# A change to a kernel

A Trainium2 kernel in raw Bass. Each change is traced through the code before it is run; then its result is given, and at the end why.

## The inputs

From the reference program:

~~~python
D_MODEL = 2048
BATCH = 1
SEQ = 256
DEPTH = 1
HEAD_DIM = 128
MIX_WIDTH = D_MODEL
NSA_HEADS = MIX_WIDTH // 2 // HEAD_DIM
NSA_KV_GROUPS = 2
NSA_HPG = NSA_HEADS // NSA_KV_GROUPS
MOBA_HEADS = MIX_WIDTH // 2 // HEAD_DIM
CMP_LEN = 32
CMP_STRIDE = 16
CMP_HIDDEN = HEAD_DIM
SEL_LEN = 64
SEL_TOPK = 16
WINDOW = 512
MOBA_BLOCK = 256
MOBA_TOPK = 3
D_FF = 4 * D_MODEL
ROPE_THETA = 10000.0
EPS = 1e-6
NSA_Q_CHUNK = 64
MOBA_Q_CHUNK = 16
NSA_Q_W = NSA_HEADS * HEAD_DIM
NSA_KV_W = NSA_KV_GROUPS * HEAD_DIM
NSA_GATE_W = 3 * NSA_HEADS
MOBA_W = MOBA_HEADS * HEAD_DIM
IN_WIDTHS = (NSA_Q_W,) + (NSA_KV_W,) * 6 + (NSA_GATE_W, MOBA_W, MOBA_W, MOBA_W)
IN_COLS = sum(IN_WIDTHS)
CHUNK = 64
Q_BLOCK = 128
SB_HEAD_DIM = 128
SB_WIDTH = D_MODEL // 4
SB_HEADS = SB_WIDTH // SB_HEAD_DIM
FOX_HEAD_DIM = 128
FOX_WIDTH = D_MODEL // 4
FOX_HEADS = FOX_WIDTH // FOX_HEAD_DIM
RWKV_HEAD_DIM = 64
RWKV_WIDTH = D_MODEL // 2
RWKV_HEADS = RWKV_WIDTH // RWKV_HEAD_DIM
DECAY_LORA = 64
def setup_inputs(seed=0):
    out = dict(first_inputs(seed))
    for name, value in second_inputs(seed + 1).items():
        if name != "x":
            out[name + "_2"] = value
    return out
def setup_inputs(seed=0):
    import zlib
    import numpy as np
    out = dict(_drawn_inputs(seed))
    spreads = {}
    factors = {'pre_norm_mix': 2.926,
     'cmp_k_pos': 8.0,
     'pre_norm_ffn': 2.689,
     'post_norm_ffn': 2.793,
     'rwkv_a0_2': 2.833,
     'rwkv_k_k_2': 47.485,
     'rwkv_ln_w_2': 2.933,
     'rwkv_ln_b_2': 32.023,
     'cmp_v_pos': 8.0}
    for name, (base, spread) in spreads.items():
        noise = np.random.default_rng([zlib.crc32(name.encode()), seed]).standard_normal(out[name].shape)
        drawn = base * np.exp(spread * noise) if base else spread * noise
        out[name] = __import__('jax').numpy.asarray(drawn.astype(out[name].dtype))
    for name, factor in factors.items():
        out[name] = (out[name] * factor).astype(out[name].dtype)
    return out
~~~

## The kernel

This version passes the check below. Parts that the changes do not touch are left out, as marked.

~~~python
from contextlib import ExitStack
import numpy as np
import concourse.bass as bass
from concourse import mybir
F32 = mybir.dt.float32
F32R = mybir.dt.float32r
ACT = mybir.ActivationFunctionType
ALU = mybir.AluOpType
AX = mybir.AxisListType
P = 128
D = 2048
T = 256
KT = D // P
TT = T // P
DH = 128
D_FF = 4 * D
HT = D_FF // 2 // P
EPS = 1e-6
SCALE = DH ** -0.5
NEG = -1e30
STEP_K = 4
GC = 512
GT = GC // P
RAW, SPLIT = 4, 2
SIDE = 5
CMP_LEN, CMP_STRIDE = 32, 16
NCMP = (T - CMP_LEN) // CMP_STRIDE + 1
NSA_H, GROUPS = 8, 2
QN, KC, VC, KS, VS, KW, VW, QM, KM, VM = 0, 8, 10, 12, 14, 16, 18, 20, 28, 36
PROJ1 = 44
GATES = 3 * NSA_H
SBQ, SBK, SBV, FXQ, FXK, FXV, RR, RK, RV, SPEC = 0, 4, 8, 12, 16, 20, 24, 32, 40, 48
PROJ2 = 52
RW = 1024
RT_ = RW // P
CHUNK = 64
LEVELS = [1, 2, 4, 8, 16, 32]
RHEAD = 64
RJ = 2
RTURNS = RT_ // RJ
RHEADS = 2 * RJ
HALVES = slice(0, RHEADS), slice(RHEADS, 2 * RHEADS)
MATS = RHEADS * TT
GN_EPS = 64e-5
FORGET_H, GATE_RANK = 4, 160
DECAY = float(np.exp(-0.5))
MU_R, MU_K, MU_V, W0, A0, K_K, K_A, R_K, LN_W, LN_B = range(10)
RWKV_LINKS = 34
class Layers:
    def __init__(self, layers):
        self.at = {}
        t = lin = ada = g = 0
        for name, kind, groups, spg in layers:
            self.at[name] = dict(kind=kind, groups=groups, spg=spg, t0=t, l0=lin, a0=ada, g0=g)
            assert t % RAW == 0
            n = groups * spg
            t += n * (kind != "side")
            if kind == "lin":
                lin += n
                g += groups
            else:
                ada += n
        self.order = [x[0] for x in layers]
    def __getitem__(self, name):
        return self.at[name]
    def unroll(self, name):
        L = self.at[name]
        return 1 if L["kind"] == "ada" else max(2, RAW // L["spg"])
def first_consts():
# ... lines 70 to 80 left out
    return np.concatenate([rot, np.tile(cos, (2, 1)), np.tile(sin, (2, 1)), seen.reshape(P, -1),
                           ((1 - seen) * np.float32(NEG)).reshape(P, -1)], axis=1)
def common_consts():
    i = np.arange(P)
    causal = np.where(i[None, :] <= i[:, None], 0, NEG).astype(np.float32)
    return np.concatenate([np.eye(P, dtype=np.float32), np.ones((P, P), np.float32), np.zeros((P, P), np.float32),
                           causal, np.full((P, 1), EPS, np.float32)], axis=1)
def second_consts():
    i = np.arange(P)
    strict = np.where(i[None, :] < i[:, None], 0, NEG).astype(np.float32)
    same_head = (i[:, None] // RHEAD == i[None, :] // RHEAD).astype(np.float32) / np.float32(RHEAD)
    same = i[:, None] // CHUNK == i[None, :] // CHUNK
    before = same & (i[:, None] < i[None, :])
    upto = same & (i[:, None] <= i[None, :])
    levels = [(i[:, None] // (2 * b) == i[None, :] // (2 * b)) & (i[:, None] // b % 2 == 0) & (i[None, :] // b % 2 == 1)
              for b in LEVELS]
    reset = np.tile((np.arange(T) % CHUNK != 0), (P, 1))
    return np.concatenate([np.zeros((P, P)), strict, same_head, before, upto, *levels, reset], axis=1).astype(np.float32)
VECS = ["pre_norm_mix", "post_norm_mix", "pre_norm_ffn", "post_norm_ffn",
        "norm_mix_pre_2", "norm_mix_post_2", "norm_mlp_pre_2", "norm_mlp_post_2"]
def build_program(nc, a):
    layers = [("ada_a", "ada", 8, 4), ("w_in", "lin", PROJ1 // GT, 4), ("ada_w", "side", SIDE, 4),
              ("ada_b", "ada", 16 - SIDE, 4), ("w_o", "lin", 4, 4),
              ("up_0", "lin", 8, 4), ("down_0", "lin", 4, 8), ("up_1", "lin", 8, 4), ("down_1", "lin", 4, 8),
              ("w_in2", "lin", PROJ2 // GT, 4), ("gates2", "lin", 12, 4), ("branch", "lin", 4, 4), ("w_out2", "lin", 4, 4),
              ("up2_0", "lin", 8, 4), ("down2_0", "lin", 4, 8), ("up2_1", "lin", 8, 4), ("down2_1", "lin", 4, 8)]
    L = Layers(layers)
    def matrix(ap):
        return ap.rearrange("(k p) n -> p k n", p=P)
    w_ada, w_up, w_down = matrix(a["w_ada"]), matrix(a["w_up"]), matrix(a["w_down"])
    w_up2, w_down2 = matrix(a["w_mlp_up_2"]), matrix(a["w_mlp_down_2"])
    weights = {"ada_a": (w_ada, 0, 0), "ada_b": (w_ada, 0, (8 + SIDE) * GC), "w_in": (matrix(a["w_in"]), 0, 0),
               "w_o": (matrix(a["w_o"]), 0, 0), "up_0": (w_up, 0, 0), "up_1": (w_up, 0, D_FF // 2),
               "down_0": (w_down, 0, 0), "down_1": (w_down, HT, 0),
# ... lines 115 to 118 left out
    def at(name, shape, dt, offset):
        return nc.alloc_sbuf_tensor_at(name, shape, dt, offset=offset)
    def new(name, shape, dt=F32):
        off = top[0]
        n = 4 * int(np.prod(shape[1:]))
        top[0] = (off + n + 31) // 32 * 32
        return at(name, shape, dt, off)
# ... lines 126 to 196 left out
    side = at("side", [P, 4, STEP_K, GC], F32, R0 + 44 * K1)
    side_acc = at("side_acc", [P, 2, GC], F32, R0 + 78 * K1)
# ... lines 199 to 226 left out
    def ring(name, shape):
        off = rtop[0]
        rtop[0] += 4 * int(np.prod(shape[1:]))
        assert rtop[0] <= RING0 + 64 * K1
        return at(name, shape, F32, off)
# ... lines 232 to 234 left out
    AR = [ring(f"AR{h}", [P, RJ, TT, 2, P]) for h in range(2)]
# ... lines 236 to 248 left out
    ps = nc.alloc_psum_tensor("ps", [P, 8, 512], F32)
    def flat(ap):
        return ap.rearrange("p a b -> p (a b)")
    def bank2(b):
        return flat(ps[:, b:b + 2, :])
    with ExitStack() as ctx:
        def sem(name):
            return ctx.enter_context(nc.semaphore(name))
        raw_in = [sem(f"raw_in{s}") for s in range(RAW)]
        wh_ready, wl_ready, step_done = sem("wh_ready"), sem("wl_ready"), sem("step_done")
        ada_sum, ada_rows, evacuated = sem("ada_sum"), sem("ada_rows"), sem("evacuated")
        consts_in, x_in, c1_in = sem("consts_in"), sem("x_in"), sem("c1_in")
        side_in = [sem(f"side_in{n}") for n in range(4)]
        csig_ready, mod_ready = sem("csig_ready"), sem("mod_ready")
        sq_ready, ssum_ready, std_ready = sem("sq_ready"), sem("ssum_ready"), sem("std_ready")
# ... lines 264 to 304 left out
        NB = 4
        UB = 16
        XB = 2
        class Chain:
            def __init__(self, eng, s):
                self.eng, self.s, self.n, self.off = eng, s, 0, 0
            def __call__(self, ins):
                self.n += 1
                ins.then_inc(self.s, 1)
                self.eng.wait_ge(self.s, self.off + self.n)
        def over_groups(eng, name, first, body):
            U, n = L.unroll(name), L[name]["groups"]
            for r in range(first):
                body(0, r)
            turns = (n - first) // U
            if turns > 1:
                with eng.Fori(0, turns) as i:
                    for r in range(U):
                        body(i, first + r)
            elif turns:
                for r in range(U):
                    body(0, first + r)
            for r in range(n - first - turns * U):
                body(turns, first + r)
        def raw_loads(name, i, r, s):
            l, U = L[name], L.unroll(name)
            j = r * l["spg"] + s
            return j % RAW, 16 * (l["t0"] // RAW + j // RAW + 1) + i * (16 * U * l["spg"] // RAW)
        def lin(name, i, r, s=0):
            l, U = L[name], L.unroll(name)
            return l["l0"] + r * l["spg"] + s + i * (U * l["spg"])
        def grp(name, i, r):
            return L[name]["g0"] + r + i * L.unroll(name)
        def done(name):
            l = L[name]
            return SPLIT + l["l0"] + l["groups"] * l["spg"]
        def emptied(name):
            return 2 + L[name]["g0"] + L[name]["groups"]
        def acc(name, r):
            return 2 * ((L[name]["g0"] + r) % 2)
        subs = []
        for g in range(GROUPS):
            q = QN + 4 * g
            subs += [("full", q, [KS + g] * 4, [0 + g] * 4, 1, True, False),
                     ("full", q, [KW + g] * 4, [2 + g] * 4, 2, False, False),
                     ("cmp", q, g, None, 0, False, True)]
        for m in range(2):
            subs.append(("full", QM + 4 * m, [KM + 4 * m + h for h in range(4)], [4 + 4 * m + h for h in range(4)],
                         None, True, True))
        out_of = [g for g, n in ((0, 3), (1, 3), (2, 1), (3, 1)) for _ in range(n)]
        NSUB = len(subs)
        ADA_BEFORE, ADA_BESIDE = (1, 1), (2, 1, 1, 1, 1, 1, 1, 1)
        assert len(ADA_BESIDE) == NSUB and sum(ADA_BEFORE + ADA_BESIDE) == 16 - SIDE
        rope_pairs = [QN, QN + 2, QN + 4, QN + 6, KC, KS, KW] + list(range(QM, VM, 2))
        v_pairs = [VS, VW] + list(range(VM, PROJ1, 2))
        up_groups_before = {}
        seen_up = 0
        for name in L.order:
            if name.startswith("up"):
                up_groups_before[name] = L[name]["g0"] - seen_up
                seen_up += L[name]["groups"]
        block = ctx.enter_context(nc.Block())
        @block.sync
        def _(sp):
            sp.dma_start(cvec[:, :], a["c"]).then_inc(consts_in, 16)
            sp.dma_start(common[:, :], a["common"]).then_inc(consts_in, 16)
            sp.dma_start(vecs[:, :, :], a["vecs"]).then_inc(consts_in, 16)
            sp.dma_start(b_ada[:, :, :], a["b_ada"]).then_inc(consts_in, 16)
            sp.dma_start(x_f[:, :, :], matrix(a["x"])).then_inc(x_in, 16)
            def stream(name):
                l, U = L[name], L.unroll(name)
                w, k0, n0 = weights[name]
                def body(i, r):
                    for s in range(l["spg"]):
                        slot, _ = raw_loads(name, i, r, s)
                        if l["kind"] == "ada":
                            sp.wait_ge(ada_sum, STEP_K * (l["a0"] + r * 4 + s + 1) + i * (STEP_K * 4))
                        else:
                            sp.wait_ge(wl_ready, lin(name, i, r, s) + 1)
                        sp.dma_start(raw[:, slot, :, :],
                                     w[:, k0 + s * STEP_K:k0 + (s + 1) * STEP_K, bass.ds(n0 + r * GC + i * (U * GC), GC)]
                                     ).then_inc(raw_in[slot], 16)
                        if name == "w_in" and r == 1:
                            side_g = L["ada_a"]["groups"]
                            sp.wait_ge(ada_sum, STEP_K * (4 * side_g + s + 1) + i * (4 * STEP_K))
                            sp.dma_start(side[:, s, :, :], w_ada[:, s * STEP_K:(s + 1) * STEP_K,
                                                                 bass.ds(side_g * GC + i * GC, GC)]).then_inc(side_in[s], 16)
                if l["kind"] == "ada":
                    if l["l0"]:
                        sp.wait_ge(wl_ready, RAW + l["l0"])
                elif l["a0"]:
                    sp.wait_ge(ada_sum, STEP_K * (RAW + l["a0"]))
                over_groups(sp, name, 0, body)
            stream("ada_a")
            sp.dma_start(c1[:, :], a["c1"]).then_inc(c1_in, 16)
            sp.dma_start(gw[:, :, :], matrix(a["w_gate"])).then_inc(gw_in, 16)
            stream("w_in")
            for name in ("ada_b", "w_o", "up_0", "down_0", "up_1", "down_1"):
                stream(name)
            sp.wait_ge(roped, len(rope_pairs))
            sp.wait_ge(oL_ready, 4)
            sp.dma_start(c2[:, :], a["c2"]).then_inc(c2_in, 16)
            sp.dma_start(rwv[:, :], a["rwv"]).then_inc(c2_in, 16)
            stream("w_in2")
            sp.wait_ge(y_ready, 4 * (XB + 1))
            sp.dma_start(a["out"].rearrange("(p r) t -> p (r t)", p=P), x[:, :, :].rearrange("p a f -> p (a f)")).then_inc(x_out, 16)
            sp.wait_ge(zeroed, 1)
            with sp.Fori(0, RTURNS) as i:
                sp.wait_ge(lora_done, 1 + 3 * i)
                for part, src in ((slice(0, 64), "rwkv_w_up_2"), (slice(64, P), "rwkv_a_up_2")):
                    sp.dma_start(lw[part, 0, :], a[src][:, bass.ds(i * (RJ * P), RJ * P)]).then_inc(lw_in, 16)
                sp.dma_start(lw[:, 1, :], a["rwkv_g_up_2"][0:P, bass.ds(i * (RJ * P), RJ * P)]).then_inc(lw_in, 16)
                sp.dma_start(lw[96:P, 2, :], a["rwkv_g_up_2"][P:P + 32, bass.ds(i * (RJ * P), RJ * P)]).then_inc(lw_in, 16)
            sp.wait_ge(turn_done, RTURNS + 1)
            sp.wait_ge(x_out, 16)
            stream("gates2")
            sp.dma_start(x[:, :, :].rearrange("p a f -> p (a f)"), a["out"].rearrange("(p r) t -> p (r t)", p=P)).then_inc(x_back, 16)
            wa, wb, wc = (matrix(a[f"w_branch_{n}_2"]) for n in "abc")
            def branch_loads(i, r):
                for s, (w, k) in enumerate(((wa, 0), (wb, 0), (wc, 0), (wc, STEP_K))):
                    slot, _ = raw_loads("branch", i, r, s)
                    sp.wait_ge(wl_ready, lin("branch", i, r, s) + 1)
                    sp.dma_start(raw[:, slot, :, :], w[:, k:k + STEP_K, bass.ds(r * GC + i * (2 * GC), GC)]
                                 ).then_inc(raw_in[slot], 16)
            over_groups(sp, "branch", 0, branch_loads)
            for name in ("w_out2", "up2_0", "down2_0", "up2_1", "down2_1"):
                stream(name)
# ... lines 432 to 436 left out
        def _(act):
            act.sem_inc(gstd_ready, 1)
            chain = Chain(act, act_chain)
            def split(name, i, r, s):
                slot, count = raw_loads(name, i, r, s)
                act.wait_ge(raw_in[slot], count)
                act.wait_ge(step_done, lin(name, i, r, s) + 1)
                nc.scalar.activation(wH[:, s % SPLIT if L[name]["spg"] > 1 else r % SPLIT, :, :], raw[:, slot, :, :],
                                     ACT.Copy).then_inc(wh_ready, 1)
            def last_group(name, evac):
                n, U = L[name]["groups"], L.unroll(name)
                i = (n - 2) // U
                evac(name, i, n - 1 - i * U)
            def layer(name, evac=None, done=0, when=1, before=None, rows=None):
                spg = L[name]["spg"]
                def body(i, r):
                    peeled = isinstance(i, int) and i == 0 and r == 0
                    for s in range(spg):
                        if not (peeled and s < done):
                            split(name, i, r, s)
                        if rows and peeled and s == min(5, spg - 1):
                            take_rows(*rows)
                        if before and peeled and s == min(1, spg - 1):
                            last_group(*before)
                        if evac and s == min(when, spg - 1) and not peeled:
                            evac(name, i, r - 1)
                over_groups(act, name, 1, body)
            def copy_to(dst, func=ACT.Copy):
                def evac(name, i, r):
                    act.wait_ge(step_done, SPLIT + lin(name, i, r, L[name]["spg"] - 1) + 1)
                    nc.scalar.activation(flat(dst[:, bass.ds(GT * r + i * (GT * L.unroll(name)), GT), :]),
                                         bank2(acc(name, r)), func).then_inc(evacuated, 1)
                return evac
            def square_relu(name, i, r):
                act.wait_ge(step_done, SPLIT + lin(name, i, r, L[name]["spg"] - 1) + 1)
                g = grp(name, i, r) - up_groups_before[name] + 1
                act.wait_ge(hidL_ready, g)
                nc.scalar.activation(hid[:, :], bank2(acc(name, r)), ACT.Relu).then_inc(evacuated, 1)
                act.wait_ge(evacuated, 2 + grp(name, i, r) + 1)
                nc.scalar.activation(hid[:, :], hid[:, :], ACT.Square).then_inc(sqr_ready, 1)
                act.wait_ge(sqr_ready, g)
                nc.scalar.activation(flat(hidH[:, bass.ds(GT * r + i * (GT * L.unroll(name)), GT), :]), hid[:, :],
                                     ACT.Copy).then_inc(hidH_ready, 1)
            def squares(n, c, src, dst):
                nc.scalar.activation(flat(dst[:, :, :]), flat(src[:, GT * c:GT * (c + 1), :]), ACT.Square).then_inc(sq_ready, 1)
            def out_tokens(name, i, r):
                act.wait_ge(step_done, SPLIT + lin(name, i, r, L[name]["spg"] - 1) + 1)
                nc.scalar.activation(o[:, :, bass.ds(GC * r + i * (GC * L.unroll(name)), GC)], ps[:, acc(name, r):acc(name, r) + 2, :],
                                     ACT.Copy).then_inc(evacuated, 1)
            def token_squares(name, i, r):
                act.wait_ge(step_done, SPLIT + lin(name, i, r, L[name]["spg"] - 1) + 1)
                c = r + i * L.unroll(name)
                for t in range(TT):
                    ins = nc.scalar.activation(sqo[:, t, :], ps[:, acc(name, r) + t, :], ACT.Square, accum_out=ssq[:, t, c:c + 1])
                ins.then_inc(ssq_done, 1)
            def sum_squares(name, i, r):
                act.wait_ge(evacuated, 2 + grp(name, i, r) + 1)
                c = r + i * L.unroll(name)
                for t in range(TT):
                    ins = nc.scalar.activation(sqo[:, t, :], o[:, t, GC * c:GC * (c + 1)], ACT.Square, accum_out=ssq[:, t, c:c + 1])
                ins.then_inc(ssq_done, 1)
            def take_rows(m, dst):
                act.wait_ge(rows_done, m + 1)
                nc.scalar.activation(dst[:, :], ps[:, 4:8, :].rearrange("p a b -> p (a b)"), ACT.Copy).then_inc(rows_ready, 1)
            def root(n):
                act.wait_ge(ssum_ready, 4 * (n + 1))
                nc.scalar.activation(std[:, :], ps[:, 4, 0:T], ACT.Sqrt, bias=eps, scale=1.0 / D).then_inc(std_ready, 1)
            def pre_norm(n):
                act.wait_ge(x_in, 16)
                for c in range(KT // GT):
                    squares(n, c, x_f, sq[:, GT * c:GT * (c + 1), :])
                root(n)
            def inputs_high(m, shift=None):
                for c in range(KT // GT):
                    act.wait_ge(y_ready, 4 * m + c + 1)
                    if shift is None:
                        ins = nc.scalar.activation(flat(actH[:, GT * c:GT * (c + 1), :]), flat(sq[:, GT * c:GT * (c + 1), :]), ACT.Copy)
                    else:
                        for k in range(GT * c, GT * (c + 1)):
                            ins = nc.scalar.activation(actH[:, k, :], sq[:, k, :], ACT.Identity, bias=mod[:, shift, k:k + 1])
                    ins.then_inc(h_ready, 1)
            def token_root(m):
                act.wait_ge(var_ready, m + 1)
                nc.scalar.activation(rms[:, 0, :], rms[:, 1, :], ACT.Sqrt, bias=eps, scale=1.0 / D).then_inc(std1_ready, 1)
            def between(m, name, last):
                split(name, 0, 0, 0)
                last_group(*last)
                token_root(m)
                split(name, 0, 0, 1)
                for t in range(TT):
                    act.wait_ge(x_ready, 2 * m + t + 1)
                    chain(nc.scalar.activation(sqx[:, t, :], x[:, t, :], ACT.Square, accum_out=rms[:, 2, t:t + 1]))
                    nc.scalar.activation(rms[:, 3, t:t + 1], rms[:, 2, t:t + 1], ACT.Sqrt, bias=eps, scale=1.0 / D
                                         ).then_inc(std2_ready, 1)
# ... lines 531 to 533 left out
            for n in range(2 * (KT // GT)):
                t, c = n // (KT // GT), n % (KT // GT)
                act.wait_ge(xT_done, n + 1)
                nc.scalar.activation(x[:, t, c * GC:(c + 1) * GC], ps[:, 5 + n % 2, :], ACT.Copy).then_inc(xT_out, 1)
            for s in range(2):
                split("w_in", 0, 0, s)
# ... lines 540 to 579 left out
            def take_pT(b):
                act.wait_ge(pT_done, 2 * b + 1)
                if b:
                    act.wait_ge(pv_done, b)
                if subs[b][0] == "cmp":
                    nc.scalar.activation(flat(pcT[:, :, :]), flat(ps[0:NCMP, 4:6, :]), ACT.Copy).then_inc(pT_ready, 2)
                    return
                nc.scalar.activation(flat(pT0[:, :, :]), bank2(4), ACT.Copy).then_inc(pT_ready, 1)
                act.wait_ge(pT_done, 2 * b + 2)
                nc.scalar.activation(flat(pT1[:, :, :]), ps[:, 1, :], ACT.Copy).then_inc(pT_ready, 1)
# ... lines 590 to 606 left out
                def wait(s, per, j):
                    act.wait_ge(s, j + ahead * per + i * per)
# ... lines 609 to 628 left out
            def rwkv_turn(i, more):
                def wait(s, per, j):
                    act.wait_ge(s, j + i * per)
# ... lines 632 to 666 left out
                wait(yc_out, 1, 1)
                nc.scalar.activation(flat(yH[:, bass.ds(2 * 4 + i * RJ, RJ), :]), flat(yb[:, :, :]), ACT.Copy).then_inc(ycH_ready, 1)
            between(1, "w_in2", ("down_1", sum_squares))
            inputs_high(XB)
# ... lines 671 to 700 left out
            def take_t2(b):
                act.wait_ge(t2_done, 2 * b + 1)
                if b:
                    act.wait_ge(o2_done, b)
                nc.scalar.activation(flat(qT0[:, :, :]), bank2(4), ACT.Copy).then_inc(t2_ready, 1)
                act.wait_ge(t2_done, 2 * b + 2)
                nc.scalar.activation(flat(qT1[:, :, :]), ps[:, 1, :], ACT.Copy).then_inc(t2_ready, 1)
                act.wait_ge(o2_done, b + 1)
                nc.scalar.activation(flat(yH[:, 4 * b:4 * b + 4, :]), bank2(6), ACT.Copy).then_inc(y2H_ready, 1)
# ... lines 710 to 724 left out
            def mix_high(name, i, r):
                act.wait_ge(mix_ready, 1 + r + i * 2)
                nc.scalar.activation(flat(actH[:, bass.ds(GT * r + i * (2 * GT), GT), :]), mix[:, :], ACT.Copy
                                     ).then_inc(mixH_ready, 1)
# ... lines 729 to 743 left out
        def _(dve):
# ... lines 745 to 749 left out
            def split(name, i, r, s):
                slot, _ = raw_loads(name, i, r, s)
                l = lin(name, i, r, s)
                b = s % SPLIT if L[name]["spg"] > 1 else r % SPLIT
                dve.wait_ge(wh_ready, l + 1)
                dve.wait_ge(step_done, l + 1)
                nc.vector.tensor_tensor(wL[:, b, :, :], raw[:, slot, :, :], wH[:, b, :, :].bitcast(F32),
                                        ALU.subtract).then_inc(wl_ready, 1)
            def last_group(name, evac):
                n, U = L[name]["groups"], L.unroll(name)
                i = (n - 2) // U
                evac(name, i, n - 1 - i * U)
            def layer(name, evac=None, done=0, beside=None, before=None, rows=None, late=None):
                spg = L[name]["spg"]
                def body(i, r):
                    peeled = isinstance(i, int) and i == 0 and r == 0
                    for s in range(spg):
# ... lines 767 to 779 left out
            def diagonals(coefficient, dst):
                for c in range(KT // GT):
                    ins = nc.vector.tensor_tensor(dst[:, GT * c:GT * (c + 1), :], ident.unsqueeze(1).to_broadcast([P, GT, P]),
                                                  coef[:, coefficient, GT * c:GT * (c + 1)].unsqueeze(2).to_broadcast([P, GT, P]),
                                                  ALU.mult)
                ins.then_inc(diag_ready, 1)
            def add_tokens(name, i, r):
                dve.wait_ge(step_done, SPLIT + lin(name, i, r, L[name]["spg"] - 1) + 1)
                c = r + i * L.unroll(name)
                d = o[:, :, GC * c:GC * (c + 1)]
                nc.vector.tensor_tensor(d, ps[:, acc(name, r):acc(name, r) + 2, :], d, ALU.add).then_inc(evacuated, 1)
            def scale_tokens(m):
                def evac(name, i, r):
                    c = r + i * L.unroll(name)
                    dve.wait_ge(rows_ready, m + 1)
                    dve.wait_ge(ssq_done, 4 * m + c + 1)
                    d = o[:, :, GC * c:GC * (c + 1)]
                    of_row = (rows_b if m % 2 else rows_a)[:, GC * c:GC * (c + 1)].unsqueeze(1).to_broadcast([P, TT, GC])
                    if m % 2:
                        nc.vector.tensor_tensor(d, d, of_row, ALU.mult).then_inc(o_scaled, 1)
                    else:
                        nc.vector.tensor_tensor(d, ps[:, acc(name, r):acc(name, r) + 2, :], of_row, ALU.mult).then_inc(evacuated, 1)
                return evac
            def hidden_low(name, i, r):
                dve.wait_ge(hidH_ready, grp(name, i, r) - up_groups_before[name] + 1)
                at_ = bass.ds(GT * r + i * (GT * L.unroll(name)), GT)
                nc.vector.tensor_tensor(flat(hidL[:, at_, :]), hid[:, :], flat(hidH[:, at_, :]).bitcast(F32),
                                        ALU.subtract).then_inc(hidL_ready, 1)
            def rstd(n):
                dve.wait_ge(std_ready, n + 1)
                link(nc.vector.reciprocal(std[:, :], std[:, :]))
            def tiles(c):
                return range(GT * c, GT * (c + 1))
            def token_scale(m):
                dve.wait_ge(ssq_done, 4 * (m + 1))
                nc.vector.tensor_reduce(rms[:, 1, :], ssq[:, :, :], AX.X, ALU.add).then_inc(var_ready, 1)
                dve.wait_ge(std1_ready, m + 1)
                link(nc.vector.reciprocal(rms[:, 0, :], rms[:, 0, :]))
            def residual(m):
                token_scale(m)
                if m == XB:
                    dve.wait_ge(x_back, 16)
                for t in range(TT):
                    nc.vector.scalar_tensor_tensor(x[:, t, :], o[:, t, :], rms[:, 0, t:t + 1], x[:, t, :], ALU.mult, ALU.add
                                                   ).then_inc(x_ready, 1)
                for t in range(TT):
                    dve.wait_ge(std2_ready, 2 * m + t + 1)
                    link(nc.vector.reciprocal(rms[:, 3, t:t + 1], rms[:, 3, t:t + 1]))
                    nc.vector.tensor_scalar(z_t[:, t, :], x[:, t, :], rms[:, 3, t:t + 1], None, ALU.mult).then_inc(z_ready, 1)
# ... lines 829 to 856 left out
                            part = slice(GT * (c - 1), GT * c)
                            ins = nc.vector.tensor_tensor(flat(actL[:, part, :]), flat(sq[:, part, :]),
                                                          flat(actH[:, part, :]).bitcast(F32), ALU.subtract)
                        else:
                            for k in tiles(c - 1):
                                ins = nc.vector.scalar_tensor_tensor(actL[:, k, :], sq[:, k, :], mod[:, shift, k:k + 1],
                                                                     actH[:, k, :].bitcast(F32), ALU.add, ALU.subtract)
                        ins.then_inc(act_ready, 1)
            def first_splits(name):
                for s in range(2):
                    split(name, 0, 0, s)
            def ada_step(g, s_, w, sums, i=0, per=0):
                for k in range(STEP_K):
                    n = s_ * STEP_K + k
                    if n < 2:
                        ins = nc.vector.tensor_scalar(sums[:, n % 2, :], w[:, k, :], csig[:, n:n + 1], None, ALU.mult)
                    else:
                        dve.wait_ge(ada_sum, STEP_K * RAW + 4 * STEP_K * g + n - 1 + i * (4 * STEP_K * per))
                        ins = nc.vector.scalar_tensor_tensor(sums[:, n % 2, :], w[:, k, :], csig[:, n:n + 1], sums[:, n % 2, :],
                                                             ALU.mult, ALU.add)
                    ins.then_inc(ada_sum, 1)
            def ada(g, i=0, per=0):
                dve.wait_ge(ada_rows, g + 1 + i * per)
                for s_ in range(4):
                    dve.wait_ge(raw_in[s_], ada_raw(g) + i * (16 * per))
                    ada_step(g, s_, raw[:, s_, :, :], ada_acc[:, g % 2, :, :], i, per)
            def beside_w_in(i, r, s):
                s_ = 4 * (r - 1) + s - 2
                if not 0 <= s_ < 4:
                    return
                g = L["ada_a"]["groups"]
                if s_ == 0:
                    dve.wait_ge(ada_rows, 2 + g + i)
                dve.wait_ge(side_in[s_], 16 + i * 16)
                ada_step(g, s_, side[:, s_, :, :], side_acc, i, 1)
            def ada_raw(g):
                n, m = L["ada_a"]["groups"], L["ada_a"]["groups"] + SIDE
                return 16 * (L["ada_a"]["t0"] // RAW + 1 + g) if g < n else 16 * (L["ada_b"]["t0"] // RAW + 1 + g - m)
            dve.wait_ge(csig_ready, 1)
            link(nc.vector.tensor_tensor(csig[:, :], csig[:, :], cvec[:, :], ALU.mult))
            with dve.Fori(0, L["ada_a"]["groups"] // 2) as i:
                for r in range(2):
                    ada(r, i, 2)
            dve.wait_ge(ada_rows, 2 + L["ada_a"]["groups"])
            psm = ps[:, 0, 0:6 * KT].rearrange("p (j k) -> p j k", k=KT)
            ins = nc.vector.tensor_tensor(mod[:, 0:2, :], psm[:, 0:2, :], b_ada[:, 0:2, :], ALU.add)
            link(ins)
            dve.sem_inc(mod_ready, 1)
            link(nc.vector.scalar_tensor_tensor(coef[:, 0, :], mod[:, 1, :], 1.0, vecs[:, 0, :], ALU.add, ALU.mult))
            inputs_low(0, 0, 0, 0)
            first_splits("w_in")
            dve.wait_ge(gw_hi, 1)
            nc.vector.tensor_tensor(gwL[:, :, :], gw[:, :, :], gwH[:, :, :].bitcast(F32), ALU.subtract
                                    ).then_inc(gw_lo, 1)
            layer("w_in", None, 2, beside_w_in)
            ada_next = [L["ada_a"]["groups"] + SIDE]
            c0, c1_ = L["ada_a"]["groups"] * GT, (L["ada_a"]["groups"] + SIDE) * GT
            dve.wait_ge(ada_rows, 2 + L["ada_a"]["groups"] + SIDE)
            nc.vector.tensor_tensor(flat(mod[:, :, :])[:, c0:c1_], ps[:, 6, c0:c1_], flat(b_ada[:, :, :])[:, c0:c1_], ALU.add)
            def ada_groups(n):
                for _ in range(n):
                    ada(ada_next[0])
                    ada_next[0] += 1
            dve.wait_ge(evacuated, emptied("w_in"))
            ada_groups(ADA_BEFORE[0])
            for n, p in enumerate(rope_pairs):
                dve.wait_ge(rotated, n + 1)
# ... lines 924 to 937 left out
            ins.then_inc(xc_ready, 1)
            ada_groups(ADA_BEFORE[1])
            dve.wait_ge(cmp_sig, 1)
            nc.vector.tensor_tensor(flat(chtok[:, :, :]), ps[0:GROUPS * NCMP, 6, 0:2 * P], flat(chtok[:, :, :]), ALU.mult
# ... lines 942 to 964 left out
            def weights_of(b):
# ... lines 966 to 977 left out
                ins = nc.vector.reciprocal(r, r)
                if gk is not None:
                    link(ins)
                    gt = gate[:, :, :].rearrange("p t (h c) -> p t h c", c=3)[:, :, q:q + 4, gk]
# ... lines 982 to 985 left out
            for b in range(NSUB):
# ... lines 987 to 990 left out
                if subs[b][6]:
                    g = out_of[b]
                    dve.wait_ge(oH_ready, g + 1)
                    nc.vector.tensor_tensor(flat(actL[:, 4 * g:4 * g + 4, :]), bank2(6),
                                            flat(actH[:, 4 * g:4 * g + 4, :]).bitcast(F32), ALU.subtract
                                            ).then_inc(oL_ready, 1)
            dve.wait_ge(ada_rows, 2 + 6 * KT // GT)
            link(nc.vector.tensor_tensor(flat(mod[:, :, :])[:, c1_:], ps[:, 0, c1_:6 * KT], flat(b_ada[:, :, :])[:, c1_:], ALU.add))
            dve.sem_inc(mod_ready, 1)
# ... lines 1000 to 1017 left out
                def wait(s, per, j):
                    dve.wait_ge(s, j + ahead * per + i * per)
                def turn(base):
                    return base + ahead * RJ + i * RJ
# ... lines 1022 to 1073 left out
                def wait(s, per, j):
                    dve.wait_ge(s, j + i * per)
# ... lines 1076 to 1083 left out
                def masks(n, dst):
                    for h in range(RHEADS):
                        wait(mat_done, 8, 4 * n + h + 1)
                        nc.vector.tensor_tensor(dst[:, 2 * h:2 * h + 2, :], ps[:, 4 * n + h, :].rearrange("p (i c) -> p i c", i=TT),
                                                token_mask.unsqueeze(1).to_broadcast([P, TT, 2 * P]), ALU.mult).then_inc(mat_masked, 1)
# ... lines 1089 to 1139 left out
            def masked2(b, mask, first, second):
                dve.wait_ge(s2_done, b + 1)
                nc.vector.tensor_tensor(first, ps[:, 1, :].rearrange("p (h n) -> p h n", h=4),
                                        mask[:, P:2 * P].unsqueeze(1).to_broadcast([P, 4, P]), ALU.add)
                link(nc.vector.tensor_tensor(second, bank2(2).rearrange("p (h n) -> p h n", h=4),
                                             mask.unsqueeze(1).to_broadcast([P, 4, T]), ALU.add))
# ... lines 1146 to 1162 left out
            def y_low(b):
                dve.wait_ge(y2H_ready, b + 1)
                nc.vector.tensor_tensor(flat(yL[:, 4 * b:4 * b + 4, :]), bank2(6), flat(yH[:, 4 * b:4 * b + 4, :]).bitcast(F32),
                                        ALU.subtract).then_inc(y2L_ready, 1)
# ... lines 1167 to 1218 left out
            def branch(i, r):
                split("branch", i, r, 0)
                split("branch", i, r, 1)
                if not (isinstance(i, int) and i == 0 and r == 0):
                    gated(2, "branch", i, r - 1)
                split("branch", i, r, 2)
                gated(0, "branch", i, r)
                split("branch", i, r, 3)
                gated(1, "branch", i, r)
# ... lines 1228 to 1248 left out
        def _(pool):
            pool.wait_ge(c1_in, 16)
            pool.wait_ge(evacuated, emptied("w_in"))
            for n, p in enumerate(rope_pairs):
                if n >= 2:
# ... lines 1254 to 1270 left out
            def rwkv_shift(i, ahead):
                for d, base in ((d0, RR), (d1, RK), (d2, RV)):
                    z = proj2[:, bass.ds(base + ahead * RJ + i * RJ, RJ), :]
                    nc.gpsimd.tensor_tensor(d[:, :, 0:1], causal[:, 0:RJ].unsqueeze(2), z[:, :, 0:1], ALU.subtract)
                    ins = nc.gpsimd.tensor_tensor(d[:, :, 1:T], z[:, :, 0:T - 1], z[:, :, 1:T], ALU.subtract)
                ins.then_inc(shifted_z, 1)
# ... lines 1277 to 1305 left out
        def _(pe):
# ... lines 1307 to 1310 left out
            def norm_part(n, c, src):
                pe.wait_ge(sq_ready, 4 * n + c + 1)
                for k in range(GT):
                    ins = nc.tensor.matmul(ps[:, 4, 0:T], ones, src[:, k, :], start=(c == 0 and k == 0), stop=(c == 3 and k == GT - 1))
                ins.then_inc(ssum_ready, 1)
            def pre_norm(n):
                for c in range(KT // GT):
                    norm_part(n, c, sq[:, GT * c:GT * (c + 1), :])
            def ada_total(g, i=0, per=0, sums=None, bank=0):
                pe.wait_ge(ada_sum, STEP_K * (RAW + 4 * (g + 1)) + i * (STEP_K * 4 * per))
                if sums is None:
                    sums = ada_acc[:, g % 2, :, :]
                for n in range(GT):
                    for j in range(2):
                        ins = nc.tensor.matmul(ps[:, bank, bass.ds(n + g * GT + i * (GT * per), 1)], sums[:, j, n * P:(n + 1) * P],
                                               ones[:, 0:1], start=(n == 0 and j == 0), stop=(j == 1), skip_group_check=True)
                ins.then_inc(ada_rows, 1)
            def tokens_out(bank, src, t, c):
                for j in range(GT):
                    ins = nc.tensor.transpose(ps[:, bank, j * P:(j + 1) * P], src[:, GT * c + j, t * P:(t + 1) * P], ident)
                return ins
            def coefficient_rows(m, diag):
                pe.wait_ge(diag_ready, m + 1)
                for c in range(KT // GT):
                    ins = nc.tensor.matmul(ps[:, 4 + c, :], ones, flat(diag[:, GT * c:GT * (c + 1), :]), start=True, stop=True)
                ins.then_inc(rows_done, 1)
            def layer_t(name, xH, xL, arrives=None, rows=None):
                spg = L[name]["spg"]
                pe.wait_ge(evacuated, 2 + L[name]["g0"])
                def body(i, r):
                    pe.wait_ge(evacuated, grp(name, i, r) + 1)
                    peeled = isinstance(i, int) and i == 0 and r == 0
                    for s in range(spg):
                        if arrives and peeled:
                            pe.wait_ge(arrives[0], arrives[1] + s + 1)
                        pe.wait_ge(wl_ready, RAW + lin(name, i, r, s) + 1)
                        b = s % SPLIT
                        for k in range(STEP_K):
                            kk = s * STEP_K + k
                            for t in range(TT):
                                ts = slice(t * P, (t + 1) * P)
                                for j, (v, w) in enumerate(((xH, wH), (xH, wL), (xL, wH))):
                                    ins = nc.tensor.matmul(ps[:, acc(name, r) + t, :], v[:, kk, ts], w[:, b, k, :],
                                                           start=(kk == 0 and j == 0), stop=(kk == STEP_K * spg - 1 and j == 2),
                                                           skip_group_check=True)
                        ins.then_inc(step_done, 1)
                        if rows and peeled and s == min(4, spg - 2):
                            coefficient_rows(*rows)
                over_groups(pe, name, 1, body)
            def turned(m, parts):
                for c, t in parts:
                    if c >= 2:
                        pe.wait_ge(y_ready, 4 * (m + 1) + c - 1)
                    else:
                        pe.wait_ge(z_ready, 2 * m + t + 1)
                    for k in range(GT * c, GT * (c + 1)):
                        ins = nc.tensor.transpose(ps[:, 4 + k // 2 % 4, k % 2 * T + t * P:k % 2 * T + (t + 1) * P],
                                                  z_t[:, t, k * P:(k + 1) * P], ident)
                    if t:
                        ins.then_inc(hT_done, 1)
            def layer(name, xH, xL, arrives=None, turn=None):
                spg = L[name]["spg"]
                pe.wait_ge(evacuated, 2 + L[name]["g0"])
                def body(i, r):
                    pe.wait_ge(evacuated, grp(name, i, r) + 1)
                    for s in range(spg):
                        if arrives and isinstance(i, int) and i == 0 and r == 0:
                            pe.wait_ge(arrives[0], arrives[1] + s + 1)
                        pe.wait_ge(wl_ready, RAW + lin(name, i, r, s) + 1)
                        b = s % SPLIT if spg > 1 else r % SPLIT
                        for k in range(STEP_K):
                            kk = s * STEP_K + k
                            for n in range(GT):
                                out = ps[:, acc(name, r) + n // 2, (n % 2) * T:(n % 2 + 1) * T]
                                cols = slice(n * P, (n + 1) * P)
                                for j, (w, v) in enumerate(((wH, xH), (wH, xL), (wL, xH))):
                                    ins = nc.tensor.matmul(out, w[:, b, k, cols], v[:, kk, :],
                                                           start=(kk == 0 and j == 0 and n % 2 == 0),
                                                           stop=(kk == STEP_K * spg - 1 and j == 2), skip_group_check=True)
                        ins.then_inc(step_done, 1)
                        if name == "w_in" and r == 2 and s == 2:
                            ada_total(L["ada_a"]["groups"], i, 1, side_acc, 6)
                        if turn is not None and isinstance(i, int) and i == 0 and r == 0 and s == 0:
                            turned(turn, ((2, 0), (2, 1), (3, 0), (3, 1)))
                over_groups(pe, name, 1, body)
            pe.wait_ge(consts_in, 64)
            pre_norm(0)
            for n in range(2 * (KT // GT)):
                if n >= 2:
                    pe.wait_ge(xT_out, n - 1)
                tokens_out(5 + n % 2, x_f, n // (KT // GT), n % (KT // GT)).then_inc(xT_done, 1)
            with pe.Fori(0, L["ada_a"]["groups"] // 2) as i:
                for r in range(2):
                    ada_total(r, i, 2)
            layer("w_in", actH, actL, (act_ready, 0))
            pe.wait_ge(gw_lo, 1)
            for t in range(TT):
                for k in range(KT):
                    for j, (v, w) in enumerate(((actH, gwH), (actL, gwH), (actH, gwL))):
                        ins = nc.tensor.matmul(ps[:, 5, t * GATES:(t + 1) * GATES], v[:, k, t * P:(t + 1) * P], w[:, k, :],
                                               start=(t == 0 and k == 0 and j == 0), stop=(k == KT - 1 and j == 2),
                                               skip_group_check=True)
            ins.then_inc(gate_done, 1)
            pe.wait_ge(evacuated, emptied("w_in"))
            ada_next = [L["ada_a"]["groups"] + SIDE]
            def ada_totals(n):
                for _ in range(n):
                    ada_total(ada_next[0])
                    ada_next[0] += 1
            pe.wait_ge(c1_in, 16)
            for n, p in enumerate(rope_pairs):
# ... lines 1422 to 1425 left out
                if n == 0:
                    ada_totals(ADA_BEFORE[0])
            pe.wait_ge(xc_ready, 1)
            for n in range(2):
# ... lines 1430 to 1434 left out
            for n, p in enumerate(v_pairs):
# ... lines 1436 to 1441 left out
                ins.then_inc(vT_done, 1)
            ada_totals(ADA_BEFORE[1])
            pe.wait_ge(cmp_hid, 1)
            for n in range(2):
# ... lines 1446 to 1532 left out
                def wait(s, per, j):
                    pe.wait_ge(s, j + ahead * per + i * per)
# ... lines 1535 to 1559 left out
                def wait(s, per, j):
                    pe.wait_ge(s, j + i * per)
# ... lines 1562 to 1590 left out
                def each(f, out, lhs, rhs_):
                    for m in range(4 * f, 4 * f + 4):
                        ins = nc.tensor.matmul(ps[:, out + f, m % 4 * P:(m % 4 + 1) * P], lhs[:, m, :], rhs_[:, m, :],
                                               start=(m % 4 == 0), stop=True, skip_group_check=True)
                    return ins
# ... lines 1596 to 1759 left out
    def own(n):
        return given[n][0]
    def col(v):
        return v.reshape(-1, P).T
# ... lines 1764 to 1785 left out
def kernel(**inputs):
    import concourse.bacc as bacc
    from concourse.bass_utils import run_bass_kernel_spmd
    nc = bacc.Bacc("TRN2", target_bir_lowering=False, num_devices=1)
    arrays = host_layout(inputs)
    args = {n: nc.dram_tensor(n, v.shape, F32, kind="ExternalInput").ap() for n, v in arrays.items()}
    args["out"] = nc.dram_tensor("out", (D, T), F32, kind="ExternalOutput").ap()
    build_program(nc, args)
    r = run_bass_kernel_spmd(nc, [arrays], core_ids=[0])
    return np.ascontiguousarray(r.results[0]["out"].T)[None]
~~~

## The check

Each version is built for the chip and then run in the instruction-level simulator with its race detector on. The run must end, and the outputs must be finite and agree with the reference within bounds. A version can fail by a data race, a semaphore race, a deadlock, NaN or inf, wrong values, a read of memory that it has not written, or a refusal by the build. The simulator fills memory that was never written with NaN and refuses most reads of bytes that still belong to an earlier tile. The race detector takes semaphore waits and drains, with what follows from them, as order. Queue order serves between TensorE's matmuls and transposes, except in the row-tile case below; on another engine it does not order a compute instruction's write after an earlier compute instruction's read, whatever the distance. It also counts as data races, when nothing orders them, two engines on one PSUM bank and 32-partition quadrant, reads included; two matmuls from different row tiles of one tiling mode into one bank and quadrant; and two Pool instructions in which different Q7 cores both read or both write the same 16 partitions, the cores being counted from each operand's start partition. A wait on an engine's compute instruction covers its earlier compute instructions. Most reads of SBUF or PSUM bytes last written under another tensor's name are refused, padding included.

## Change 1, to the kernel above

~~~diff
--- before.py
+++ after.py
@@ -22,7 +22,7 @@
 GC = 512
 GT = GC // P
 RAW, SPLIT = 4, 2
-SIDE = 5
+SIDE = 10
 CMP_LEN, CMP_STRIDE = 32, 16
 NCMP = (T - CMP_LEN) // CMP_STRIDE + 1
 NSA_H, GROUPS = 8, 2
@@ -353,7 +353,7 @@
                          None, True, True))
         out_of = [g for g, n in ((0, 3), (1, 3), (2, 1), (3, 1)) for _ in range(n)]
         NSUB = len(subs)
-        ADA_BEFORE, ADA_BESIDE = (1, 1), (2, 1, 1, 1, 1, 1, 1, 1)
+        ADA_BEFORE, ADA_BESIDE = (1, 1), (1, 0, 1, 0, 1, 0, 1, 0)
         assert len(ADA_BESIDE) == NSUB and sum(ADA_BEFORE + ADA_BESIDE) == 16 - SIDE
         rope_pairs = [QN, QN + 2, QN + 4, QN + 6, KC, KS, KW] + list(range(QM, VM, 2))
         v_pairs = [VS, VW] + list(range(VM, PROJ1, 2))
@@ -384,17 +384,17 @@
                         sp.dma_start(raw[:, slot, :, :],
                                      w[:, k0 + s * STEP_K:k0 + (s + 1) * STEP_K, bass.ds(n0 + r * GC + i * (U * GC), GC)]
                                      ).then_inc(raw_in[slot], 16)
-                        if name == "w_in" and r == 1:
-                            side_g = L["ada_a"]["groups"]
-                            sp.wait_ge(ada_sum, STEP_K * (4 * side_g + s + 1) + i * (4 * STEP_K))
+                        if name == "w_in" and not (isinstance(i, int) and r == 0):
+                            side_g = L["ada_a"]["groups"] + r - 1
+                            sp.wait_ge(ada_sum, STEP_K * (4 * side_g + s + 1) + i * (8 * STEP_K))
                             sp.dma_start(side[:, s, :, :], w_ada[:, s * STEP_K:(s + 1) * STEP_K,
-                                                                 bass.ds(side_g * GC + i * GC, GC)]).then_inc(side_in[s], 16)
+                                                                 bass.ds(side_g * GC + i * (2 * GC), GC)]).then_inc(side_in[s], 16)
                 if l["kind"] == "ada":
                     if l["l0"]:
                         sp.wait_ge(wl_ready, RAW + l["l0"])
                 elif l["a0"]:
                     sp.wait_ge(ada_sum, STEP_K * (RAW + l["a0"]))
-                over_groups(sp, name, 0, body)
+                over_groups(sp, name, int(name == "w_in"), body)
             stream("ada_a")
             sp.dma_start(c1[:, :], a["c1"]).then_inc(c1_in, 16)
             sp.dma_start(gw[:, :, :], matrix(a["w_gate"])).then_inc(gw_in, 16)
@@ -881,14 +881,11 @@
                     dve.wait_ge(raw_in[s_], ada_raw(g) + i * (16 * per))
                     ada_step(g, s_, raw[:, s_, :, :], ada_acc[:, g % 2, :, :], i, per)
             def beside_w_in(i, r, s):
-                s_ = 4 * (r - 1) + s - 2
-                if not 0 <= s_ < 4:
-                    return
-                g = L["ada_a"]["groups"]
-                if s_ == 0:
-                    dve.wait_ge(ada_rows, 2 + g + i)
-                dve.wait_ge(side_in[s_], 16 + i * 16)
-                ada_step(g, s_, side[:, s_, :, :], side_acc, i, 1)
+                g = L["ada_a"]["groups"] + r - 1
+                if s == 0:
+                    dve.wait_ge(ada_rows, 2 + g + i * 2)
+                dve.wait_ge(side_in[s], 16 * r + i * 32)
+                ada_step(g, s, side[:, s, :, :], side_acc, i, 2)
             def ada_raw(g):
                 n, m = L["ada_a"]["groups"], L["ada_a"]["groups"] + SIDE
                 return 16 * (L["ada_a"]["t0"] // RAW + 1 + g) if g < n else 16 * (L["ada_b"]["t0"] // RAW + 1 + g - m)
@@ -1388,8 +1385,8 @@
                                                            start=(kk == 0 and j == 0 and n % 2 == 0),
                                                            stop=(kk == STEP_K * spg - 1 and j == 2), skip_group_check=True)
                         ins.then_inc(step_done, 1)
-                        if name == "w_in" and r == 2 and s == 2:
-                            ada_total(L["ada_a"]["groups"], i, 1, side_acc, 6)
+                        if name == "w_in" and not (isinstance(i, int) and r == 0) and s == 2:
+                            ada_total(L["ada_a"]["groups"] + r - 1, i, 2, side_acc, 6)
                         if turn is not None and isinstance(i, int) and i == 0 and r == 0 and s == 0:
                             turned(turn, ((2, 0), (2, 1), (3, 0), (3, 1)))
                 over_groups(pe, name, 1, body)
~~~

### Trace

1. Hunks in order.
- `SIDE` 5 to 10: shifts `L["ada_w"]`, `L["ada_b"]`, `weights["ada_b"]`, `ada_raw`, `c1_`, and the start of `ada_next`.
- `ADA_BESIDE`: how many late ada groups run beside each attention sub.
- SP `stream`: side loads now occur in every w_in group but the first. The ada_sum wait, w_ada columns and loop split change (first group peeled).
- DVE `beside_w_in`: one side step per w_in step, with new `ada_rows`, `side_in` and `ada_sum` values, on `side` and `side_acc`.
- PE `layer`: `ada_total` into bank 6 in every non-peeled group at s == 2.

2. Static counts. `D_MODEL`=2048 and six modulation vectors of 16 tiles give 96 columns, which is 24 groups of 4. ada_a has 8, the side 10, ada_b 16-10=6. `sum(ADA_BEFORE + ADA_BESIDE)` is 2+4=6, so the assert holds. `weights["ada_b"]` starts at 18*512, group 18. The side adds 40 to `a0` and nothing to `t`, so ada_b has a0=72, t0=32+44=76 and `w_o` has a0=96.

3. SP loop split. w_in has 44//4=11 groups and U=2. With first=1 there is `body(0,0)`, then five trips with r=1,2, no remainder. Group index j=r+2i covers 1..10. Weight columns are `r*GC + i*1024`, and the last is 10*512. `lin` gives r*4+s+8i, last 2*4+3+32=43. `raw_loads` gives 16*(8+r+1)+32i, last 16*19. ACT and PE already peel one group with the same formulas, so slots and counts agree. The slot is s in each group.

4. Does SP free a side slot correctly? For `side_g`=8+r-1 it waits 4*(4*side_g+s+1)+32i. DVE's internal wait `STEP_K * RAW + 4 * STEP_K * g + n - 1` places the base at 16. Group G step s therefore ends at 16+16G+4(s+1). The SP value with G=side_g+2i is 16G+4(s+1), the end of step s of group G-1. First trip: G=8, s=0 gives 132. Middle, i=2, r=1: G=12 gives 196. Last, i=4, r=2, s=3: G=17 gives 288. Each covers the four DVE reads of that slot one group earlier. The load columns `side_g*GC + i*1024` run from 8*512 to 17*512, inside the matrix.

5. DVE wait on the load: `side_in[s]` at 16*r+32*i is 16, 32, 48, up to 160 in the last group. One DMA per group increments it by 16, and the next on that semaphore is issued only after the prior data was consumed. The Trainium skill's DMA page warns about two transfers in flight on one semaphore; the ada_sum wait excludes that here.

6. `side_acc` is single. At s == 0 DVE waits `ada_rows` for 2+G. `dve.wait_ge(ada_rows, 2 + L["ada_a"]["groups"])` shows a base of 2, so that value means totals 0..G-1 are complete. First G=8 needs 10, last G=17 needs 19. PE's reads of the previous sums finish before n=0 and n=1 overwrite both halves. Within a group, step n waits 16+16G+n-1, so operation n-2 on the same half is complete, and `per`=2 adds 32 per trip.

7. PE total: `ada_total(8+r-1, i, 2, side_acc, 6)` waits 4*(4+4(g+1))+32i, i.e. 16+16(G+1), the end of DVE step 3 of the same group. Can this deadlock, as PE stands after s=2 while DVE must reach s=3? DVE's split at s=3 needs `step_done` l+1; with base SPLIT=2 that is step s=1 complete, and PE signalled s=2 before the total. ACT's split has the same wait. Raw for s=3 waits only for the prior group's split, and the side load only for the prior group's ada step. DVE therefore reaches beside step 3 whether it comes before or after the split.

8. Next group: DVE s=0 waits for total G-1, already issued by PE at s=2 of the previous group and needing no later DVE work. SP interleaves raw(j,s) and side(j,s), each waiting only on group j-1 work. No cycle forms, at j=1, j=5 or j=10.

9. PSUM bank 6: the total writes columns n+4g+8i, i.e. 32..71. `start` on the first matmul clears bits in the bank but not data, as the Trainium skill's PSUM page states, so earlier totals survive. n>0 overwrites on clear bits, then j=1 accumulates. DVE later waits ada_rows 2+8+10=20 and reads `ps[:, 6, 32:72]`. The gate matmuls use bank 5, w_in accumulators banks 0..3.

10. Is the earlier first use of bank 6 safe against ACT's transposed-x read? It now starts in group 1 as before the group 2 position. PE needs `wl_ready` for that group, which DVE raises after `wh_ready` from ACT splits issued after the `xT_out` copies. A wait on an engine's compute instruction covers its earlier compute instructions, so the read is ordered.

11. Reuse of the `side` bytes after w_in. DVE's last reads now fall in group 10, s=3. PE's total in group 10 waits for them before PE issues the s=3 matmuls, and ACT's last evacuation waits for that step. Any user behind `emptied("w_in")` or the last step_done is ordered after both DVE's and PE's reads. Other aliases lie in left-out allocation lines.

12. ada_b: SP waits 4*(72+s+1)+16i, the end of group 17's step s, beside `wl_ready` 4+44. `ada_raw(18)` is 16*(19+1)=320; 8+11 groups loaded before give 304 plus 16, which agrees. `w_o` waits 4*100=400=16+16*24. Bank 0 columns 72..95 are written by six totals, and DVE reads `c1_:` after ada_rows 26. The two `mod` slices meet at 72.

13. Zero entries in `ADA_BESIDE`: `ada_groups(0)` and `ada_totals(0)` loop no times. The consuming lines inside the sub loops are left out, so whether an ordering leaned on a total in each sub is not visible.

14. The removed guard: the old `if not 0 <= s_ < 4: return` also rejected r=0. The new body with r=0 would take g=7 and wait `side_in[s]` at 0, reading `side` without a wait on a load. Whether DVE's `layer` calls `beside` when `peeled` is in a left-out line (`layer`, partly left out). The printed part computes `peeled`, and ACT's twin tests `not peeled` for evac; SP and PE edits both exclude group 0. The point stays open, without a printed fault.

15. Weighing: every visible count, slot, column and semaphore value agrees at the first, middle and last trips. The riskiest new access is DVE overwriting `side_acc` once per w_in group, closed by `dve.wait_ge(ada_rows, 2 + g + i * 2)`. Residual risk is the unseen peeled call, which would show as a read of unwritten memory, and the unseen attention ordering. The forecast is a pass.

Verdict before the run: it passes the check (chance of passing: 80 in 100).

### Result

The version passed the check. It also gave the right result on a Trainium2 chip.

## Why change 1 passed

A near version failed with a data race:

~~~text
RaceCondition: Single-core race (core 0)
WRITE(side_105) without proper synchronization with prior op WRITE(side_105) that updates side_in1 to 16, but this WRITE only waited on side_in1 >= 0. Both are SDMA packets (numbered per (queue, engine) ring, over the whole run, in the order their producers registered them): prior is packets on HWDGE queue of SP (qSPDynamicHW) engines 0,1,2,3,4,5,6,7,8,9,10,11,12,13,14,15 (#42 on engine 0); current is packets on HWDGE queue of SP (qSPDynamicHW) engines 0,1,2,3,4,5,6,7,8,9,10,11,12,13,14,15 (#50 on engine 0): same ring (engine 0), but no packet from #42 up to (not including) #50 carries DMB or  [cut]
[cut]
~~~

From that version to this one:

~~~diff
--- before.py
+++ after.py
@@ -395,5 +395,5 @@
                 elif l["a0"]:
                     sp.wait_ge(ada_sum, STEP_K * (RAW + l["a0"]))
-                over_groups(sp, name, 0, body)
+                over_groups(sp, name, int(name == "w_in"), body)
             stream("ada_a")
             sp.dma_start(c1[:, :], a["c1"]).then_inc(c1_in, 16)
~~~

The fragile place is which w_in groups issue a side load on SP. `over_groups(sp, name, int(name == "w_in"), body)` peels group 0, so `not (isinstance(i, int) and r == 0)` admits exactly groups 1 to 10, which load ada groups 8 to 17. Each reload of `side[:, s]` waits on `ada_sum`. For ada group 9 at s=1 the value is 4*(36+1+1)=152, the end of DVE's step 1 of group 8. That step began after `dve.wait_ge(side_in[s], 16 * r + i * 32)`, so the earlier DMA had landed and been read.

With `first` at 0, r=0 and r=1 both sit inside the `Fori`, where `i` is no int. The guard lets r=0 through with `side_g` = 7. Group 7 belongs to ada_a, and DVE reads it from `raw` with no `side_in` wait. The next load of slot 1, group 8, waits for `ada_sum` 4*(32+1+1)=136, the end of group 7's step 1, which says nothing about the first side DMA. The message shows this: two SP writes of side, the later ordered only by `side_in1 >= 0`. The DMA page of the Trainium skill gives the same rule: a shared queue does not order two DMAs; the completion semaphore does. By the code, that version's side loads would also end at ada group 16, since `body(5, 0)` skips the load, so the columns of group 17 would never be loaded (not run to that point).

The trace in hindsight. The forecast was right. Step 3 (the peeled loop covers groups 1..10) together with steps 4 and 5 decided it, though no step worked out what `first` = 0 would do. Step 4 is false for the first trip: "Each covers the four DVE reads of that slot one group earlier". The value 132 marks group 7's step 0, which reads `raw`; no side read precedes the first load, so nothing needed covering there. The other counts recompute: 196, 288, 10, 19, 20, 26, 320, 400. Step 14 rested on the left-out part of DVE's `layer`; the pass shows that no peeled call does harm. Step 13's left-out sub loops and step 11's left-out aliases showed no fault in this run.

To carry over. When DMA loads are guarded by an `isinstance(i, int)` test, enumerate which groups the loop split really admits, and check that each reload's wait follows from a consumer that waited on the previous load's semaphore.
